# A change to a kernel

A Trainium2 kernel in Tile for eight cores. Each change is traced through the code before it is run; then its result is given, and at the end why.

## The inputs

From the reference program:

~~~python
D_MODEL = 1024
BATCH = 1
SEQ = 1024
DEPTH = 1
GRID_W = 64
CTX_LEN = 256
N_MIXERS = 2
A_HEADS = 4
A_DK = 128
A_DV = 256
N_DIR = 2
CHUNK = 64
D_FF = 2816
EPS = 1e-6
A_PROJ = 2 * A_HEADS * A_DK + A_HEADS * A_DV + D_MODEL + 2 * N_DIR * A_HEADS
N_A = sum(1 for i in range(DEPTH) if i % N_MIXERS == 0)
N_B = DEPTH - N_A
kernel_name = "hybrid_mlstm_shortconv_convglu_prefix_dit"
_drawn_inputs = setup_float32
def setup_float32(seed: int = 0) -> dict:
    key = jax.random.key(0)
    ks = jax.random.split(key, 24)
    nrm = lambda k, s, sc: jax.random.normal(k, s, jnp.float32) * sc
    D = D_MODEL
    b_i = nrm(ks[10], (N_A, N_DIR, A_HEADS), 0.1)
    b_f = jnp.linspace(3.0, 6.0, A_HEADS, dtype=jnp.float32) + nrm(ks[11], (N_A, N_DIR, A_HEADS), 0.1)
    a_b_gate = jnp.stack([b_i, b_f], axis=1).reshape(N_A, 2 * N_DIR * A_HEADS)
    return {
        "x": nrm(ks[0], (BATCH, SEQ, D), 1.0),
        "c": nrm(ks[1], (BATCH, D), 1.0),
        "ctx": nrm(ks[2], (BATCH, CTX_LEN, D), 1.0),
        "c_ctx": nrm(ks[3], (D,), 1.0),
        "w_mod": nrm(ks[4], (DEPTH, D, 6 * D), 0.5 * D ** -0.5),
        "b_mod": nrm(ks[5], (DEPTH, 6 * D), 0.02),
        "g_mix": 1.0 + nrm(ks[6], (DEPTH, D), 0.05),
        "g_ffn": 1.0 + nrm(ks[7], (DEPTH, D), 0.05),
        "a_w_in": nrm(ks[8], (N_A, D, A_PROJ), D ** -0.5),
        "a_b_gate": a_b_gate,
        "a_head_gain": 1.0 + nrm(ks[9], (N_A, A_HEADS * A_DV), 0.05),
        "a_w_out": nrm(ks[12], (N_A, A_HEADS * A_DV, D), (A_HEADS * A_DV) ** -0.5),
        "b_w_in": nrm(ks[13], (N_B, D, 3 * D), D ** -0.5),
        "b_w_conv": nrm(ks[14], (N_B, 3, D), 3 ** -0.5),
        "b_w_out": nrm(ks[15], (N_B, D, D), D ** -0.5),
        "f_w_up": nrm(ks[16], (DEPTH, D, 2 * D_FF), D ** -0.5),
        "f_w_conv": nrm(ks[17], (DEPTH, 3, D_FF), 3 ** -0.5),
        "f_b_conv": nrm(ks[18], (DEPTH, D_FF), 0.02),
        "f_w_down": nrm(ks[19], (DEPTH, D_FF, D), D_FF ** -0.5),
        "g_final": 1.0 + nrm(ks[20], (D,), 0.05),
    }
def setup_float32(seed=0):
    import zlib
    import numpy as np
    out = dict(_drawn_inputs(seed))
    spreads = {}
    factors = {'g_ffn': 3.643, 'a_head_gain': 6.609, 'f_b_conv': 8.0}
    for name, (base, spread) in spreads.items():
        noise = np.random.default_rng([zlib.crc32(name.encode()), seed]).standard_normal(out[name].shape)
        drawn = base * np.exp(spread * noise) if base else spread * noise
        out[name] = __import__('jax').numpy.asarray(drawn.astype(out[name].dtype))
    for name, factor in factors.items():
        out[name] = (out[name] * factor).astype(out[name].dtype)
    return out
def setup_inputs():
    return {k: jnp.asarray(v).astype(jnp.bfloat16) for k, v in setup_float32(0).items()}
~~~

## The kernel

This version passes the check below.

~~~python
import numpy as np
import concourse.bass as bass
from concourse import mybir
from concourse.replica_groups import get_cc_xor_peer_info
BF = mybir.dt.bfloat16
F32 = mybir.dt.float32
ALU = mybir.AluOpType
ACT = mybir.ActivationFunctionType
AX = mybir.AxisListType
P = 128
D = 1024
KD = 8
DFF = 2816
NF = 22
EPS = 1e-6
GROUPS = [list(range(8))]
BIG = 1.0e30
def input_shard_spec():
    return {}
def kernel(tc, ins, outs):
    nc = tc.nc
    out = outs[0]
    pid = nc.partition_id()
    half = pid % 2
    head = pid // 2
    x = ins["x"][0]
    ctxd = ins["ctx"][0]
    w_mod = ins["w_mod"][0]
    b_mod = ins["b_mod"]
    w_in = ins["a_w_in"][0]
    w_out = ins["a_w_out"][0]
    w_up = ins["f_w_up"][0]
    w_dn = ins["f_w_down"][0]
    tab = np.zeros((8, 4), np.float32)
    for k in range(8):
        h = k % 2
        tab[k] = [h, 1 - h, -BIG * (1 - h), -BIG * h]
    tab_d = nc.inline_tensor(tab, name="coretab")
    ii = np.arange(P)
    import ml_dtypes
    eye_d = nc.inline_tensor(np.eye(P).astype(ml_dtypes.bfloat16), name="eyetab")
    cst = np.zeros((P, 4, P), np.float32)
    cst[:, 0] = (ii[:, None] <= ii[None, :])
    cst[:, 1] = (ii[:, None] >= ii[None, :])
    cst[:, 2] = np.where(ii[:, None] <= ii[None, :], BIG, 0.0)
    cst[:, 3] = np.where(ii[:, None] >= ii[None, :], BIG, 0.0)
    cst_d = nc.inline_tensor(cst.reshape(P, 4 * P), name="csttab")
    sel = np.zeros((2, 2, P), np.float32)
    sel[0, 0] = -1.0
    sel[1, 1] = -1.0
    sel_d = nc.inline_tensor(sel.reshape(2, 2 * P).astype(ml_dtypes.bfloat16), name="seltab")
    from contextlib import ExitStack
    with ExitStack() as es:
        cp = es.enter_context(tc.sbuf_pool(name="cp", bufs=1))
        wp = es.enter_context(tc.sbuf_pool(name="wp", bufs=1))
        pp = es.enter_context(tc.psum_pool(name="pp", bufs=6))
        pg = es.enter_context(tc.psum_pool(name="pg", bufs=2))
        es1 = ExitStack()
        ep = es1.enter_context(tc.sbuf_pool(name="ep", bufs=1))
        es2 = ExitStack()
        e1 = es2.enter_context(tc.sbuf_pool(name="e1", bufs=1))
        def psb(shape, dt=F32):
            return pp.tile(shape, dt, name="ps", tag="ps")
        def pss(shape, dt=F32):
            return pg.tile(shape, dt, name="pss", tag="pss")
        ET = mybir.EngineType
        order_a = tc.manual_schedule(engines={ET.PE, ET.DVE, ET.Activation, ET.SP})
        order_a.__enter__()
        crow = e1.tile([16, P], BF, name="crow")
        nc.scalar.dma_start(out=crow[0:8, :], in_=ins["c"][0].rearrange("(k p) -> k p", p=P))
        nc.scalar.dma_start(out=crow[8:16, :], in_=ins["c_ctx"].rearrange("(k p) -> k p", p=P))
        nc.scalar.preload_act_table_set("natural_log_exp_and_others")
        wm1 = e1.tile([P, KD, 256], BF, name="wm1")
        nc.sync.dma_start(out=wm1[:], in_=w_mod[:, bass.ds(pid * 256, 256)].rearrange("(k p) c -> p k c", p=P))
        identb = cp.tile([P, P], BF, name="identb")
        nc.scalar.dma_start(out=identb[:], in_=eye_d[:])
        xl = e1.tile([P, 4, D], BF, name="xl")
        for c in range(4):
            nc.sync.dma_start(out=xl[:, c, :], in_=x[bass.ds(half * 512 + c * P, P), :])
        xc = e1.tile([P, 2, D], BF, name="xc")
        wz = e1.tile([P, 512], BF, name="wz")
        nc.vector.memset(wz[:], 1.0)
        onesf = cp.tile([P, P], F32, name="onesf")
        nc.vector.memset(onesf[:], 1.0)
        nones = cp.tile([4, P], F32, name="nones")
        nc.vector.memset(nones[:], -1.0)
        onesb = cp.tile([P, P], BF, name="onesb")
        nc.vector.memset(onesb[:], 1.0)
        zf = cp.tile([P, 8], F32, name="zf")
        nc.vector.memset(zf[:], 0.0)
        lf = ep.tile([P, 2, 8], F32, name="lf")
        nc.vector.memset(lf[:], 0.0)
        off = ep.tile([P, 2, 8], F32, name="off")
        nc.vector.memset(off[:], 0.0)
        epst = cp.tile([P, 2], F32, name="epst")
        nc.vector.memset(epst[:, 0:1], D * EPS)
        nc.vector.memset(epst[:, 1:2], EPS)
        negbig = cp.tile([2, 512], F32, name="negbig")
        nc.vector.memset(negbig[:], -BIG)
        vrow2 = ep.tile([56, P], BF, name="vrow2")
        nc.scalar.dma_start(out=vrow2[0:48, :], in_=b_mod[0].rearrange("(j p) -> j p", p=P))
        nc.scalar.dma_start(out=vrow2[48:56, :], in_=ins["g_mix"][0].rearrange("(f p) -> f p", p=P))
        ctab = cp.tile([P, 4], F32, name="ctab")
        nc.gpsimd.dma_start(out=ctab[:], in_=tab_d[bass.ds(pid, 1), :].broadcast_to([P, 4]))
        bgt = ep.tile([P, 16], BF, name="bgt")
        nc.gpsimd.dma_start(out=bgt[:], in_=ins["a_b_gate"][0:1, :].broadcast_to([P, 16]))
        selt = cp.tile([2, 2, P], BF, name="selt")
        nc.gpsimd.dma_start(out=selt[:].rearrange("p a b -> p (a b)"), in_=sel_d[:])
        identf_t = cp.tile([P, P], F32, name="identf_t")
        nc.vector.tensor_copy(out=identf_t[:], in_=identb[:])
        identf = identf_t[:]
        def warm(t, n):
            for _ in range(n):
                nc.tensor.matmul(t[:], lhsT=wz[:, 0:P], rhs=wz[:], start=True, stop=True)
        jk0 = pss([P, 512])
        warm(jk0, 6)
        cth = e1.tile([16, P], F32, name="cth")
        nc.scalar.activation(cth[:], crow[:], ACT.Exp, scale=-1.0)
        nc.scalar.activation(cth[:], cth[:], ACT.Ln, bias=1.0)
        nc.scalar.activation(cth[:], cth[:], ACT.Exp, scale=-1.0)
        csl = e1.tile([16, P], BF, name="csl")
        nc.vector.tensor_tensor(csl[:], crow[:], cth[:], ALU.mult)
        ps = pss([P, 16], BF)
        nc.tensor.transpose(ps[:], csl[:], identb[0:16, 0:16])
        scT = ep.tile([P, 2, KD], BF, name="scT")
        nc.vector.tensor_copy(out=scT[:].rearrange("p a k -> p (a k)"), in_=ps[:])
        psm = pss([P, 2, 2])
        for j in range(2):
            for k in range(KD):
                nc.tensor.matmul(psm[:, j, :], lhsT=wm1[:, k, j * P:(j + 1) * P], rhs=scT[:, :, k], start=(k == 0), stop=(k == KD - 1))
        m1c = e1.tile([P, 2, 2], F32, name="m1c")
        nc.vector.tensor_copy(out=m1c[:].rearrange("p i j -> p j i"), in_=psm[:])
        psr = pss([4, P])
        nc.tensor.transpose(psr[:], m1c[:].rearrange("p i j -> p (i j)"), identf)
        m1 = e1.tile([4, P], F32, name="m1")
        nc.vector.tensor_copy(out=m1[:], in_=psr[:])
        m1all = e1.tile([4, 8, P], F32, name="m1all")
        with tc.collective(replica_groups=GROUPS, shared_outs=[m1all[:]], sems=1, stream="m1") as cc:
            (recv,) = cc.sems
            inc = cc.remote_dma_broadcast_einops(m1all[:], m1[:], remote_sem=recv, repeat="R p f -> S p R f")
            cc.wait_inc(recv, inc, acquire=[m1all[:]])
        wg = ep.tile([P, KD, 16], BF, name="wg")
        nc.vector.tensor_copy(out=xc[0:1, 0, 0:1], in_=m1[0:1, 0:1])
        for c in range(2):
            nc.sync.dma_start(out=xc[:, c, :], in_=ctxd[c * P:(c + 1) * P, :])
        nc.sync.dma_start(out=wg[:], in_=w_in[:, 3072:3088].rearrange("(k p) c -> p k c", p=P))
        wkv = ep.tile([P, KD, 384], BF, name="wkv")
        nc.sync.dma_start(out=wkv[:, :, 0:128], in_=w_in[:, bass.ds(head * 128 + 512, 128)].rearrange("(k p) c -> p k c", p=P))
        nc.sync.dma_start(out=wkv[:, :, 128:384], in_=w_in[:, bass.ds(head * 256 + 1024, 256)].rearrange("(k p) c -> p k c", p=P))
        cstf = cp.tile([P, 4, P], F32, name="cstf")
        nc.sync.dma_start(out=cstf[:].rearrange("p a b -> p (a b)"), in_=cst_d[:])
        wq = ep.tile([P, KD, 128], BF, name="wq")
        nc.sync.dma_start(out=wq[:], in_=w_in[:, bass.ds(head * 128, 128)].rearrange("(k p) c -> p k c", p=P))
        wm2 = ep.tile([P, KD, 512], BF, name="wm2")
        nc.sync.dma_start(out=wm2[:], in_=w_mod[:, bass.ds(pid * 512 + 2048, 512)].rearrange("(k p) c -> p k c", p=P))
        wo = ep.tile([P, KD, 256], BF, name="wo")
        nc.sync.dma_start(out=wo[:], in_=w_in[:, bass.ds(head * 256 + 2048, 256)].rearrange("(k p) c -> p k c", p=P))
        gainB = ep.tile([P, 256], BF, name="gainB")
        nc.sync.dma_start(out=gainB[:], in_=ins["a_head_gain"][0:1, bass.ds(head * 256, 256)].broadcast_to([P, 256]))
        wout = wp.tile([P, KD, D], BF, name="wout")
        nc.sync.dma_start(out=wout[:, 0:4, :], in_=w_out[0:512, :].rearrange("(k p) c -> p k c", p=P))
        vrow = ep.tile([104, P], BF, name="vrow")
        xo = ep.tile([P, D], BF, name="xo")
        GRP = [(0, 3), (3, 7), (7, 11), (11, 15), (15, 19), (19, 22)]
        wup, wupg, wupv = [], [], []
        for gi, (a, b) in enumerate(GRP):
            wu = wp.tile([P, 2 * KD, (b - a) * P], BF, name=f"wu{gi}")
            wup.append(wu)
            wupg.append(wu[:, 0:KD, :])
            wupv.append(wu[:, KD:2 * KD, :])
        def load_g(gi):
            a, b = GRP[gi]
            nc.sync.dma_start(out=wupg[gi], in_=w_up[:, a * P:b * P].rearrange("(k p) c -> p k c", p=P))
        def load_v(gi):
            a, b = GRP[gi]
            nc.sync.dma_start(out=wupv[gi], in_=w_up[:, DFF + a * P:DFF + b * P].rearrange("(k p) c -> p k c", p=P))
        def load_up(gi):
            load_g(gi)
            load_v(gi)
        ss = e1.tile([P, 6], F32, name="ss")
        junk = e1.tile([P, D], BF, name="junk")
        junk2 = e1.tile([P, D], BF, name="junk2")
        junk3 = e1.tile([P, D], BF, name="junk3")
        rs = e1.tile([P, 6], F32, name="rs")
        xn = e1.tile([P, 6, D], BF, name="xn")
        src = [xl[:, 0, :], xl[:, 1, :], xl[:, 2, :], xl[:, 3, :], xc[:, 0, :], xc[:, 1, :]]
        def sq_act(i):
            nc.scalar.activation(junk[:], src[i], ACT.Square, accum_out=ss[:, i:i + 1])
        def sq_dve(i):
            nc.vector.scalar_tensor_tensor(junk2[:], src[i], 1.0, src[i], ALU.mult, ALU.mult, accum_out=ss[:, i:i + 1])
        def rstd(a, b):
            nc.scalar.activation(rs[:, a:b], ss[:, a:b], ACT.Ln, bias=epst[:, 0:1])
            nc.scalar.activation(rs[:, a:b], rs[:, a:b], ACT.Exp, scale=-0.5)
        def norm(i):
            nc.vector.tensor_scalar(xn[:, i, :], src[i], rs[:, i:i + 1], 32.0, ALU.mult, ALU.mult)
        hxT = ep.tile([P, KD, 768], BF, name="hxT")
        psv2 = pss([P, 56], BF)
        nc.tensor.transpose(psv2[:], vrow2[:], identb[0:56, 0:56])
        vec2 = cp.tile([P, 56], F32, name="vec2")
        nc.vector.tensor_copy(out=vec2[:], in_=psv2[:])
        jk = pss([P, 512])
        warm(jk, 5)
        pts = [psb([P, 2, 512], BF) for _ in range(4)]
        ptc = [psb([P, 4, 256], BF) for _ in range(2)]
        def tr(c):
            for k in range(KD):
                if c < 4:
                    nc.tensor.transpose(pts[k // 2][:, k % 2, c * P:(c + 1) * P], xn[:, c, k * P:(k + 1) * P], identb[:])
                else:
                    nc.tensor.transpose(ptc[k // 4][:, k % 4, (c - 4) * P:(c - 3) * P], xn[:, c, k * P:(k + 1) * P], identb[:])
        sq_act(0)
        rstd(0, 1)
        sq_dve(1)
        norm(0)
        tr(0)
        warm(jk, 2)
        sq_act(2)
        rstd(1, 3)
        norm(1)
        norm(2)
        tr(1)
        sq_act(3)
        rstd(3, 4)
        sq_dve(4)
        ps = pss([P, 8, 2, 2])
        for r in range(8):
            nc.tensor.transpose(ps[:, r, :, :].rearrange("p i j -> p (i j)"), m1all[:, r, :], identf[0:4, 0:4])
        tr(2)
        norm(3)
        tr(3)
        sq_act(5)
        rstd(4, 6)
        mod1 = cp.tile([P, 16, 2], F32, name="mod1")
        nc.vector.tensor_tensor(mod1[:].rearrange("p (r j) i -> p r j i", j=2), ps[:].rearrange("p r i j -> p r j i"), vec2[:, 0:16].rearrange("p (r j) -> p r j", j=2).unsqueeze(3).to_broadcast([P, 8, 2, 2]), ALU.add)
        A1 = cp.tile([P, 2, KD], F32, name="A1")
        for i in range(2):
            nc.vector.scalar_tensor_tensor(A1[:, i, :], mod1[:, 8:16, i], 1.0, vec2[:, 48:56], ALU.add, ALU.mult)
        bgh = ep.tile([P, 4], BF, name="bgh")
        nc.vector.tensor_copy(out=bgh[:], in_=bgt[:].rearrange("p (j h) -> p j h", h=4)[:, :, bass.ds(head, 1)].rearrange("p j h -> p (j h)"))
        norm(4)
        norm(5)
        jk3 = pss([P, 512])
        tr(4)
        tr(5)
        warm(jk3, 2)
        def ev_act(o, i, k, v):
            nc.scalar.activation(o, i, ACT.Identity, bias=mod1[:, k, v:v + 1], scale=A1[:, v, k:k + 1])
        def ev_dve(o, i, k, v):
            nc.vector.tensor_scalar(o, i, A1[:, v, k:k + 1], mod1[:, k, v:v + 1], ALU.mult, ALU.add)
        for k in range(KD):
            (ev_act if k // 2 in (0, 2) else ev_dve)(hxT[:, k, 0:512], pts[k // 2][:, k % 2, :], k, 0)
        for k in range(KD):
            (ev_act if k < 4 else ev_dve)(hxT[:, k, 512:768], ptc[k // 4][:, k % 4, :], k, 1)
        es2.close()
        e2 = es1.enter_context(tc.sbuf_pool(name="e2", bufs=1, reuse_waits="tile"))
        e3 = es1.enter_context(tc.sbuf_pool(name="e3", bufs=3, reuse_waits="tile"))
        Ks = ep.tile([P, 6, P], BF, name="Ks")
        Vs = ep.tile([P, 6, 257], BF, name="Vs")
        nc.gpsimd.memset(Vs[:, :, 256:257], 1.0)
        maskm = e2.tile([P, 2, P], BF, name="maskm")
        nc.gpsimd.tensor_copy(out=maskm[:], in_=cstf[:, 2:4, :])
        pks = {}
        def kv(i, ks=range(KD)):
            if i not in pks:
                pks[i] = psb([P, 384])
            for k in ks:
                nc.tensor.matmul(pks[i][:], lhsT=hxT[:, k, i * P:(i + 1) * P], rhs=wkv[:, k, :], start=(k == 0), stop=(k == KD - 1))
        def kv_out(i):
            nc.scalar.activation(Ks[:, i, :], pks[i][:, 0:128], ACT.Copy, scale=128.0 ** -0.5)
            nc.scalar.activation(Vs[:, i, 0:256], pks[i][:, 128:384], ACT.Copy)
        pgt = pss([P, 6, 16])
        def gates(tiles, ks):
            for q, k in enumerate(ks):
                for i in tiles:
                    nc.tensor.matmul(pgt[:, i, :], lhsT=hxT[:, k, i * P:(i + 1) * P], rhs=wg[:, k, :], start=(i == 0 and q == 0), stop=(q == KD - 1), skip_group_check=True)
        gates(range(4), (0, 2, 1, 3, 6, 4, 7, 5))
        kv(0)
        gates(range(4, 6), (4, 0, 5, 1, 6, 2, 7, 3))
        kv(1)
        gt = ep.tile([P, 6, 4], F32, name="gt")
        nc.vector.tensor_tensor(gt[:].unsqueeze(3), pgt[:].rearrange("p i (j h) -> p i j h", h=4)[:, :, :, bass.ds(head, 1)], bgh[:].unsqueeze(1).unsqueeze(3).to_broadcast([P, 6, 4, 1]), ALU.add)
        af = ep.tile([P, 6, 2], F32, name="af")
        nc.vector.scalar_tensor_tensor(af[:], gt[:, :, 2:4], -1.0, gt[:, :, 2:4], ALU.mult, ALU.max)
        nc.scalar.activation(af[:], af[:], ACT.Exp, scale=-1.0)
        nc.scalar.activation(af[:], af[:], ACT.Ln, bias=1.0)
        nc.vector.scalar_tensor_tensor(lf[:, 0, 0:4], gt[:, 0:4, 2], 0.0, af[:, 0:4, 0], ALU.min, ALU.subtract)
        nc.vector.scalar_tensor_tensor(lf[:, 1, 1:7], gt[:, :, 3], 0.0, af[:, :, 1], ALU.min, ALU.subtract)
        nc.vector.scalar_tensor_tensor(lf[:, 0, 5:7], gt[:, 4:6, 2], 0.0, af[:, 4:6, 0], ALU.min, ALU.subtract)
        nc.vector.tensor_tensor_scan(off[:, 0, 1:5], lf[:, 0, 0:4], zf[:, 0:4], 0.0, ALU.add, ALU.add)
        nc.vector.tensor_tensor_scan(off[:, 1, 3::-1], lf[:, 1, 4:0:-1], zf[:, 0:4], 0.0, ALU.add, ALU.add)
        nc.vector.tensor_copy(out=off[:, 0, 6:7], in_=lf[:, 0, 5:6])
        nc.vector.tensor_copy(out=off[:, 1, 5:6], in_=lf[:, 1, 6:7])
        nc.vector.tensor_add(off[:, :, 7:8], lf[:, :, 5:6], lf[:, :, 6:7])
        kv_out(0)
        pb = pss([P, 2, 8])
        nc.tensor.matmul(pb[:, 0, :], lhsT=cstf[:, 0, :], rhs=lf[:, 0, :], start=True, stop=False, skip_group_check=True)
        nc.tensor.matmul(pb[:, 1, :], lhsT=cstf[:, 1, :], rhs=lf[:, 1, :], start=False, stop=False, skip_group_check=True)
        nc.tensor.matmul(pb[:].rearrange("p d i -> p (d i)"), lhsT=onesf[:], rhs=off[:].rearrange("p d i -> p (d i)"), start=False, stop=True, skip_group_check=True)
        kv(2, range(4))
        av = ep.tile([P, 2, 6], F32, name="av")
        nc.vector.tensor_tensor(av[:, 0, 0:4], gt[:, 0:4, 0], pb[:, 0, 0:4], ALU.subtract)
        nc.vector.tensor_tensor(av[:, 1, :], gt[:, :, 1], pb[:, 1, 1:7], ALU.subtract)
        nc.vector.tensor_tensor(av[:, 0, 4:6], gt[:, 4:6, 0], pb[:, 0, 5:7], ALU.subtract)
        am = ep.tile([P, 4], F32, name="am")
        nc.vector.tensor_reduce(am[:, 0:2], av[:, :, 0:4], AX.X, ALU.max)
        nc.vector.tensor_reduce(am[:, 2:4], av[:, :, 4:6], AX.X, ALU.max)
        on_f, on_b = ctab[:, 0:1], ctab[:, 1:2]
        tmpc = ep.tile([P, 4], F32, name="tmpc")
        asel = ep.tile([P, 4], F32, name="asel")
        RG = ep.tile([P, 2, 2], F32, name="RG")
        nc.vector.tensor_copy(out=RG[:, 0, 1:2], in_=pb[:, 0, 4:5])
        nc.vector.tensor_copy(out=RG[:, 1, 1:2], in_=pb[:, 1, 0:1])
        gctx = ep.tile([P, 2], F32, name="gctx")
        nc.vector.tensor_copy(out=gctx[:], in_=pb[:, :, 7])
        nc.vector.tensor_scalar(tmpc[:], av[:, 0, 0:4], on_b, None, ALU.mult)
        nc.vector.scalar_tensor_tensor(asel[:], av[:, 1, 0:4], on_f, tmpc[:], ALU.mult, ALU.add)
        kv_out(1)
        avb = ep.tile([P, 2, 4], BF, name="avb")
        nc.vector.tensor_copy(out=avb[:], in_=av[:, :, 0:4])
        pam = pss([4, P])
        nc.tensor.transpose(pam[:], am[:], identf)
        par = psb([2, 512], BF)
        for c in range(4):
            nc.tensor.transpose(par[:, c * P:(c + 1) * P], avb[:, :, c], identb[:])
        psm2 = psb([P, 4])
        for j in range(4):
            for k in range(KD):
                nc.tensor.matmul(psm2[:, j:j + 1], lhsT=wm2[:, k, j * P:(j + 1) * P], rhs=scT[:, 0, k:k + 1], start=(k == 0), stop=(k == KD - 1))
        mx = ep.tile([4, 1], F32, name="mx")
        nc.vector.tensor_reduce(mx[:], pam[:], AX.X, ALU.max)
        dg = ep.tile([4, 4], F32, name="dg")
        nc.vector.tensor_scalar(dg[:], identf[0:4, 0:4], mx[:], None, ALU.mult)
        pmx = pss([P, 4])
        nc.tensor.matmul(pmx[:], lhsT=nones[:], rhs=dg[:], start=True, stop=True)
        kv(2, range(4, 8))
        kv(3)
        nc.vector.tensor_copy(out=RG[:, :, 0], in_=pmx[:, 0:2])
        sumr = ep.tile([P, 2], F32, name="sumr")
        tm2 = ep.tile([P, 2], F32, name="tm2")
        nc.vector.tensor_scalar(tm2[:], RG[:, 0, :], on_b, None, ALU.mult)
        nc.vector.scalar_tensor_tensor(sumr[:], RG[:, 1, :], on_f, tm2[:], ALU.mult, ALU.add)
        nR4 = ep.tile([P, 2], F32, name="nR4")
        nc.vector.tensor_scalar(nR4[:], pmx[:, 2:4], 0.0, None, ALU.min)
        sall = ep.tile([1, 8, 2], F32, name="sall")
        with tc.collective(replica_groups=GROUPS, shared_outs=[sall[:]], sems=1, stream="sc") as cc:
            (recv,) = cc.sems
            inc = cc.remote_dma_broadcast_einops(sall[:], sumr[0:1, :], remote_sem=recv, repeat="R p f -> S p R f")
            cc.wait_inc(recv, inc, acquire=[sall[:]])
        wst = ep.tile([P, 4], F32, name="wst")
        nc.scalar.activation(wst[:], asel[:], ACT.Exp, bias=sumr[:, 0:1])
        nc.vector.tensor_copy(out=wout[0:1, 4:5, 0:1], in_=sumr[0:1, 0:1].unsqueeze(1))
        nc.sync.dma_start(out=wout[:, 4:8, :], in_=w_out[512:1024, :].rearrange("(k p) c -> p k c", p=P))
        load_g(0)
        nc.sync.dma_start(out=vrow[0:66, :], in_=ins["f_w_conv"][0].rearrange("a (f p) -> (a f) p", p=P))
        nc.sync.dma_start(out=vrow[66:88, :], in_=ins["f_b_conv"][0].rearrange("(f p) -> f p", p=P))
        nc.sync.dma_start(out=vrow[88:96, :], in_=ins["g_ffn"][0].rearrange("(f p) -> f p", p=P))
        nc.sync.dma_start(out=vrow[96:104, :], in_=ins["g_final"].rearrange("(f p) -> f p", p=P))
        xrw = x.rearrange("(r w) d -> r w d", w=64)
        nc.sync.dma_start(out=xo[:], in_=xrw[:, bass.ds(pid * 8, 8), :])
        kv_out(2)
        kv_out(3)
        Kw = e2.tile([P, 4, P], BF, name="Kw")
        MX = e2.tile([2, 2, 512], BF, name="MX")
        Et = e2.tile([P, 2, 2560], BF, name="Et")
        def W(d, c):
            return Et[:, d, c * 512:(c + 1) * 512]
        Ein = e2.tile([P, 2, 512], BF, name="Ein")
        Qin = e2.tile([P, 2, 512], BF, name="Qin")
        pMs = {}
        def decay(d):
            for c in range(4):
                lo, hi = (c * P, 512) if d == 0 else (0, (c + 1) * P)
                nc.scalar.activation(W(d, c)[:, lo:hi], pMs[d][:, lo:hi], ACT.Exp, bias=av[:, d, c:c + 1])
        def mask(d):
            dv = Et[:, d, :].rearrange("p (c t) -> p c t", t=640)[:, :, 0:P]
            nc.vector.tensor_tensor(dv, dv, maskm[:, d, :].unsqueeze(1).to_broadcast([P, 4, P]), ALU.min)
        def bmax(d):
            pMs[d] = pss([P, 512])
            nc.tensor.matmul(pMs[d][:], lhsT=selt[:, d, :], rhs=MX[:, d, :], start=True, stop=True)
        nc.vector.tensor_tensor_scan(MX[:, 1, ::-1], par[:, ::-1], negbig[:], -BIG, ALU.max, ALU.max)
        m2c = ep.tile([P, 4], F32, name="m2c")
        nc.vector.tensor_copy(out=m2c[:], in_=psm2[:])
        for c in range(4):
            nc.vector.tensor_scalar(Kw[:, c, :], Ks[:, c, :], wst[:, c:c + 1], None, ALU.mult)
        nc.vector.tensor_tensor_scan(MX[:, 0, :], par[:], negbig[:], -BIG, ALU.max, ALU.max)
        psr2 = pss([4, P])
        nc.tensor.transpose(psr2[:], m2c[:], identf)
        bmax(1)
        pq = psb([P, 512])
        pkt = psb([P, 512], BF)
        for k in range(KD):
            nc.tensor.matmul(pq[:], lhsT=wq[:, k, :], rhs=hxT[:, k, 0:512], start=(k == 0), stop=(k == KD - 1))
        for c in range(4):
            nc.tensor.transpose(pkt[:, c * P:(c + 1) * P], Ks[:, c, :], identb[:])
        m2 = ep.tile([4, P], F32, name="m2")
        sp_ = ep.tile([1, 2], F32, name="sp_")
        partner = head * 2 + 1 - half
        nc.vector.tensor_copy(out=m2[:], in_=psr2[:])
        nc.vector.tensor_copy(out=sp_[:], in_=sall[:, bass.ds(partner, 1), :].rearrange("p a b -> p (a b)"))
        decay(1)
        wcx = ep.tile([P, 2, 2], F32, name="wcx")
        for d in range(2):
            nc.scalar.activation(wcx[:, d, :], av[:, d, 4:6], ACT.Exp, bias=nR4[:, d:d + 1])
        QT = e2.tile([P, 512], BF, name="QT")
        nc.scalar.activation(QT[:], pq[:], ACT.Copy)
        KT = e2.tile([P, 512], BF, name="KT")
        nc.scalar.activation(KT[:], pkt[:], ACT.Copy)
        bmax(0)
        psp = psb([P, 2])
        nc.tensor.matmul(psp[:, 0:1], lhsT=nones[0:1, :], rhs=sp_[:, 0:1], start=True, stop=True)
        nc.tensor.matmul(psp[:, 1:2], lhsT=onesf[0:1, :], rhs=sp_[:, 1:2], start=True, stop=True)
        pst = psb([P, 257])
        for c in range(4):
            nc.tensor.matmul(pst[:], lhsT=Kw[:, c, :], rhs=Vs[:, c, :], start=(c == 0), stop=(c == 3))
        Cown = e2.tile([P, 260], BF, name="Cown")
        nc.gpsimd.memset(Cown[:, 257:260], 0.0)
        bcum = ep.tile([P, 2, 4], F32, name="bcum")
        nc.vector.tensor_tensor(bcum[:].rearrange("p d i -> p i d"), gt[:, 0:4, 0:2], av[:, :, 0:4].rearrange("p d i -> p i d"), ALU.subtract)
        Rce = ep.tile([P, 2], F32, name="Rce")
        nc.vector.tensor_sub(Rce[:], gctx[:], nR4[:])
        mask(1)
        pSs = [psb([P, 512]) for _ in range(4)]
        for c in range(4):
            nc.tensor.matmul(pSs[c][:], lhsT=KT[:, c * P:(c + 1) * P], rhs=QT[:], start=True, stop=True)
        nc.scalar.activation(Cown[:, 0:257], pst[:], ACT.Copy)
        Cpar = e2.tile([P, 257], BF, name="Cpar")
        with tc.collective(replica_groups=GROUPS, shared_outs=[Cpar[:]], sems=1, stream="st") as cc:
            (recv,) = cc.sems
            for arm in tc.SwitchCoreId([mybir.EngineType.Pool], n=128):
                peer = get_cc_xor_peer_info(arm.logical, 1, node_id_4=arm.node_id_4)
                cc.remote_dma(Cpar[:], Cown[:, 0:257], remote_sem=recv, pid=peer.peer_pid, routing_id=peer.peer_routing_id, dma_engine_mask=peer.peer_dma_mask)
                cc.wait_inc(recv, peer.peer_dma_mask.bit_count(), acquire=[Cpar[:]])
        nc.scalar.activation(wupv[0][0:1, 0:1, 0:1], Cown[0:1, 0:1].unsqueeze(1), ACT.Copy)
        load_v(0)
        load_up(1)
        load_g(2)
        m2all = ep.tile([4, 8, P], F32, name="m2all")
        with tc.collective(replica_groups=GROUPS, shared_outs=[m2all[:]], sems=1, stream="m2") as cc:
            (recv,) = cc.sems
            inc = cc.remote_dma_broadcast_einops(m2all[:], m2[:], remote_sem=recv, repeat="R p f -> S p R f")
            cc.wait_inc(recv, inc, acquire=[m2all[:]])
        RP = ep.tile([P, 2], F32, name="RP")
        gP = ep.tile([P, 2], F32, name="gP")
        nc.vector.scalar_tensor_tensor(RP[:], ctab[:, 0:2], psp[:, 0:1], ctab[:, 2:4], ALU.mult, ALU.add)
        nc.vector.tensor_scalar(gP[:], ctab[:, 0:2], psp[:, 1:2], None, ALU.mult)
        Rm = ep.tile([P, 2], F32, name="Rm")
        nc.vector.tensor_max(Rm[:], Rce[:], RP[:])
        nR = ep.tile([P, 2], F32, name="nR")
        nc.vector.scalar_tensor_tensor(nR[:], Rm[:], -1.0, gP[:], ALU.mult, ALU.subtract)
        es_ = ep.tile([P, 2, 4], F32, name="es_")
        for d in (1, 0):
            nc.scalar.activation(es_[:, d, :], av[:, d, 0:4], ACT.Exp, bias=nR[:, d:d + 1])
        Rin = ep.tile([P, 2], F32, name="Rin")
        nc.vector.tensor_add(Rin[:], Rm[:], gP[:])
        cw = ep.tile([P, 2, 2], F32, name="cw")
        nc.vector.tensor_sub(cw[:, 0, :], Rce[:], Rm[:])
        nc.vector.tensor_sub(cw[:, 1, :], RP[:], Rm[:])
        def score(d, c):
            lo, hi = (c * P, 512) if d == 0 else (0, (c + 1) * P)
            nc.vector.scalar_tensor_tensor(W(d, c)[:, lo:hi], W(d, c)[:, lo:hi], es_[:, d, c:c + 1], pSs[c][:, lo:hi], ALU.min, ALU.mult)
        decay(0)
        kv(4)
        pfl = psb([P, 2, 4, 2], BF)
        for d in range(2):
            for c in range(4):
                nc.tensor.transpose(pfl[:, d, c, :], MX[:, d, c * P:(c + 1) * P], identb[0:2, 0:2])
        kv_out(4)
        score(1, 0)
        score(1, 1)
        score(1, 2)
        score(1, 3)
        mask(0)
        score(0, 0)
        score(0, 1)
        score(0, 2)
        score(0, 3)
        kv(5)
        for d in range(2):
            nc.scalar.activation(Ein[:, d, :], pMs[d][:], ACT.Exp, bias=Rin[:, d:d + 1])
        kv_out(5)
        flo = ep.tile([P, 2, 4], F32, name="flo")
        for d in range(2):
            nc.vector.tensor_scalar(Ein[:, d, :], Ein[:, d, :], 1.0, None, ALU.min)
            nc.gpsimd.tensor_tensor(Qin[:, d, :], Ein[:, d, :], QT[:], ALU.mult)
        Kcw = e2.tile([P, 2, 2, P], BF, name="Kcw")
        def kcw(c2):
            for d in range(2):
                nc.vector.tensor_scalar(Kcw[:, d, c2, :], Ks[:, 4 + c2, :], wcx[:, d, c2:c2 + 1], None, ALU.mult)
        kcw(0)
        kcw(1)
        for d in range(2):
            nc.vector.tensor_scalar(flo[:, d, :], pfl[:, d, :, d], Rin[:, d:d + 1], -1.0, ALU.max, ALU.mult)
        nc.vector.tensor_tensor(flo[:], flo[:], bcum[:], ALU.subtract)
        nc.scalar.activation(cw[:], cw[:], ACT.Exp)
        nc.scalar.activation(flo[:], flo[:], ACT.Exp)
        pos = {}
        def oproj(q):
            pos[q] = psb([P, 2, 256])
            for c in range(2):
                for k in range(KD):
                    nc.tensor.matmul(pos[q][:, c, :], lhsT=hxT[:, k, (q * 2 + c) * P:(q * 2 + c + 1) * P], rhs=wo[:, k, :], start=(k == 0), stop=(k == KD - 1))
        sg = e2.tile([P, 4, 256], F32, name="sg")
        def sig(q):
            s_ = sg[:, 2 * q:2 * q + 2, :]
            nc.scalar.activation(s_, pos[q][:], ACT.Exp, scale=-1.0)
            nc.scalar.activation(s_, s_, ACT.Ln, bias=1.0)
            nc.scalar.activation(s_, s_, ACT.Exp, scale=-1.0)
            nc.gpsimd.tensor_tensor(s_, s_, gainB[:].unsqueeze(1).to_broadcast([P, 2, 256]), ALU.mult)
        oproj(0)
        Cctx = e2.tile([P, 2, 257], F32, name="Cctx")
        pcx = [psb([P, 257]) for _ in range(2)]
        for d in range(2):
            for c in range(2):
                nc.tensor.matmul(pcx[d][:], lhsT=Kcw[:, d, c, :], rhs=Vs[:, 4 + c, :], start=(c == 0), stop=(c == 1))
            nc.scalar.activation(Cctx[:, d, :], pcx[d][:], ACT.Copy, scale=cw[:, 0, d:d + 1])
        Cin = e2.tile([P, 2, 257], BF, name="Cin")
        for d in range(2):
            nc.vector.scalar_tensor_tensor(Cin[:, d, :], Cpar[:], cw[:, 1, d:d + 1], Cctx[:, d, :], ALU.mult, ALU.add)
        oproj(1)
        sig(0)
        sig(1)
        den = ep.tile([P, 4, 2], F32, name="den")
        hs = ep.tile([P, 4], F32, name="hs")
        yp = e2.tile([P, 4, 256], BF, name="yp")
        yall = e2.tile([64, 8, 256], BF, name="yall")
        pns, pds, hhs, hts = {}, {}, {}, {}
        def pv(j):
            pds[j] = pss([P, 2])
            pns[j] = psb([P, 2, 256])
            for d in range(2):
                ws = [(W(d, c)[:, j * P:(j + 1) * P], Vs[:, c, :]) for c in (range(0, j + 1) if d == 0 else range(j, 4))]
                ws.append((Qin[:, d, j * P:(j + 1) * P], Cin[:, d, :]))
                for q, (w_, v_) in enumerate(ws):
                    nc.tensor.matmul(pds[j][:, d:d + 1], lhsT=w_, rhs=v_[:, 256:257], start=(q == 0), stop=(q == len(ws) - 1))
            for d in range(2):
                ws = [(W(d, c)[:, j * P:(j + 1) * P], Vs[:, c, :]) for c in (range(0, j + 1) if d == 0 else range(j, 4))]
                ws.append((Qin[:, d, j * P:(j + 1) * P], Cin[:, d, :]))
                for q, (w_, v_) in enumerate(ws):
                    nc.tensor.matmul(pns[j][:, d, :], lhsT=w_, rhs=v_[:, 0:256], start=(q == 0), stop=(q == len(ws) - 1))
        def r_den(j):
            nc.vector.tensor_tensor(den[:, j, :], pds[j][:], flo[:, :, j], ALU.max)
            nc.vector.scalar_tensor_tensor(den[:, j, :], pds[j][:], -1.0, den[:, j, :], ALU.mult, ALU.max)
            nc.vector.reciprocal(den[:, j, :], den[:, j, :])
            hts[j] = e3.tile([P, 256], F32, name="ht")
            nc.scalar.activation(hts[j][:], pns[j][:, 0, :], ACT.Copy, scale=den[:, j, 0:1])
        def r_h(j):
            hhs[j] = e3.tile([P, 256], F32, name="hh")
            nc.vector.scalar_tensor_tensor(hhs[j][:], pns[j][:, 1, :], den[:, j, 1:2], hts[j][:], ALU.mult, ALU.add)
            nc.scalar.activation(hts[j][:], hhs[j][:], ACT.Square, accum_out=hs[:, j:j + 1])
            nc.scalar.activation(hs[:, j:j + 1], hs[:, j:j + 1], ACT.Ln, scale=1.0 / 256, bias=epst[:, 1:2])
            nc.scalar.activation(hs[:, j:j + 1], hs[:, j:j + 1], ACT.Exp, scale=-0.5)
        def r_y(j):
            nc.vector.scalar_tensor_tensor(yp[:, j, :], hhs[j][:], hs[:, j:j + 1], sg[:, j, :], ALU.mult, ALU.mult)
        pv(0)
        pv(1)
        r_den(0)
        pv(2)
        r_den(1)
        r_h(0)
        pv(3)
        r_den(2)
        r_h(1)
        r_y(0)
        r_den(3)
        r_h(2)
        r_h(3)
        r_y(1)
        r_y(2)
        r_y(3)
        pxo = psb([P, KD, P], BF)
        for k in range(KD):
            nc.tensor.transpose(pxo[:, k, :], xo[:, k * P:(k + 1) * P], identb[:])
        psv = pss([P, 104], BF)
        nc.tensor.transpose(psv[:], vrow[:], identb[0:104, 0:104])
        pm2 = pss([P, 32])
        for r in range(8):
            nc.tensor.transpose(pm2[:, r * 4:(r + 1) * 4], m2all[:, r, :], identf[0:4, 0:4])
        jk2 = psb([P, 512])
        for _ in range(10):
            nc.tensor.matmul(jk2[:], lhsT=identb[:], rhs=QT[:], start=True, stop=True)
        with tc.collective(replica_groups=GROUPS, shared_outs=[yall[:]], sems=1, stream="y") as cc:
            (recv,) = cc.sems
            tot = 0
            for rho in range(8):
                j, r = rho // 2, rho % 2
                tot += cc.remote_dma_broadcast_einops(yall[rho * 8:(rho + 1) * 8, :, :], yp[r * 64:(r + 1) * 64, j, :], remote_sem=recv, rearrange="R (S w) c -> S w R c")
            cc.wait_inc(recv, tot, acquire=[yall[:]])
        vec = cp.tile([P, 104], F32, name="vec")
        mod2 = cp.tile([P, 32], F32, name="mod2")
        A2 = cp.tile([P, KD], F32, name="A2")
        gf = cp.tile([P, KD], F32, name="gf")
        xoT = cp.tile([P, KD, P], BF, name="xoT")
        nc.vector.tensor_copy(out=vec[:], in_=psv[:])
        nc.vector.tensor_tensor(mod2[:], pm2[:], vec2[:, 16:48], ALU.add)
        nc.vector.scalar_tensor_tensor(A2[:], mod2[:, 16:24], 1.0, vec[:, 88:96], ALU.add, ALU.mult)
        nc.vector.tensor_scalar(A2[:], A2[:], 32.0, None, ALU.mult)
        nc.vector.tensor_scalar(gf[:], vec[:, 96:104], 32.0, None, ALU.mult)
        nc.scalar.activation(xoT[:], pxo[:], ACT.Copy)
        nc.vector.tensor_copy(out=wupv[2][0:1, 0:1, 0:1], in_=yp[0:1, 3:4, 0:1])
        load_v(2)
        for gi in range(3, 6):
            load_up(gi)
        ypT = cp.tile([P, KD, P], BF, name="ypT")
        for hp in range(2):
            pyt = psb([P, 4, P], BF)
            for h2_ in range(2):
                for jj in range(2):
                    for hf in range(2):
                        h = hp * 2 + h2_
                        nc.tensor.transpose(pyt[:, 2 * h2_ + jj, hf * 64:(hf + 1) * 64], yall[:, 2 * h + hf, jj * P:(jj + 1) * P], identb[0:64, 0:64])
            if hp == 0:
                nc.vector.tensor_copy(out=ypT[:, 0:4, :], in_=pyt[:])
            else:
                nc.scalar.activation(ypT[:, 4:8, :], pyt[:], ACT.Copy)
        order_a.__exit__(None, None, None)
        es1.close()
        fp = es.enter_context(tc.sbuf_pool(name="fp", bufs=1, reuse_waits="tile"))
        fw = es.enter_context(tc.sbuf_pool(name="fw", bufs=2, reuse_waits="tile"))
        wdn = fp.tile([P, NF, D], BF, name="wdn")
        for a in range(0, NF, 4):
            b = min(NF, a + 4)
            nc.sync.dma_start(out=wdn[:, a:b, :], in_=w_dn[a * P:b * P, :].rearrange("(k p) c -> p k c", p=P))
        order_b = tc.manual_schedule(engines={ET.PE, ET.DVE, ET.Activation})
        order_b.__enter__()
        x1 = fp.tile([P, KD, P], F32, name="x1")
        xa = fp.tile([P, KD, P + 1], BF, name="xa")
        sq = fp.tile([P, KD, P], BF, name="sq")
        dgf = fp.tile([P, KD, P], BF, name="dgf")
        for n in range(KD):
            nc.gpsimd.tensor_tensor(dgf[:, n, :], identb[:], gf[:, n:n + 1].to_broadcast([P, P]), ALU.mult)
        nc.vector.tensor_copy(out=xa[:, :, P], in_=mod2[:, 8:16])
        pss2 = psb([P, P])
        for n in range(KD):
            py = psb([P, P])
            for kc in range(KD):
                nc.tensor.matmul(py[:], lhsT=wout[:, kc, n * P:(n + 1) * P], rhs=ypT[:, kc, :], start=(kc == 0), stop=(kc == KD - 1))
            nc.vector.scalar_tensor_tensor(x1[:, n, :], py[:], mod2[:, n:n + 1], xoT[:, n, :], ALU.mult, ALU.add)
            nc.scalar.activation(sq[:, n, :], x1[:, n, :], ACT.Square)
            nc.vector.tensor_scalar(xa[:, n, 0:P], x1[:, n, :], A2[:, n:n + 1], None, ALU.mult)
            if n > 1:
                nc.tensor.matmul(pss2[:], lhsT=onesb[:], rhs=sq[:, n - 2, :], start=(n == 2), stop=False)
        n0 = GRP[0][1]
        pg0 = psb([P, n0, P + 1])
        pv0 = psb([P, n0, P + 1])
        for k in range(KD):
            for pt_, w_ in ((pg0, wupg[0]), (pv0, wupv[0])):
                for jj in range(n0):
                    nc.tensor.matmul(pt_[:, jj, :], lhsT=w_[:, k, jj * P:(jj + 1) * P], rhs=xa[:, k, :], start=(k == 0 and jj == 0), stop=(k == KD - 1), skip_group_check=True)
            if k in (1, 2):
                nc.tensor.matmul(pss2[:], lhsT=onesb[:], rhs=sq[:, KD - 3 + k, :], start=False, stop=(k == 2))
        rst = fp.tile([P, P], F32, name="rst")
        rstb = fp.tile([P, P], BF, name="rstb")
        nc.scalar.activation(rst[:], pss2[:], ACT.Ln, bias=epst[:, 0:1])
        nc.scalar.activation(rst[:], rst[:], ACT.Exp, scale=-0.5)
        nc.vector.tensor_copy(out=rstb[:], in_=rst[:])
        h2 = fp.tile([P, KD, P], BF, name="h2")
        for n in range(0, KD, 2):
            t = fw.tile([P, 2, P], BF, name="h2t")
            nc.vector.tensor_tensor(t[:], xa[:, n:n + 2, 0:P], rstb[:].unsqueeze(1).to_broadcast([P, 2, P]), ALU.mult)
            nc.vector.tensor_scalar(h2[:, n, :], t[:, 0, :], mod2[:, 8 + n:9 + n], None, ALU.add)
            nc.scalar.activation(h2[:, n + 1, :], t[:, 1, :], ACT.Identity, bias=mod2[:, 9 + n:10 + n])
        u = fp.tile([P, NF, P], BF, name="u")
        gv0 = fp.tile([P, 2, n0, P], F32, name="gv0")
        for gi, (a, b) in enumerate(GRP):
            nj = b - a
            def up(pt_, w_, jj, k):
                nc.tensor.matmul(pt_[:, jj, :], lhsT=w_[:, k, jj * P:(jj + 1) * P], rhs=h2[:, k, :], start=(k == 0), stop=(k == KD - 1))
            if gi == 0:
                for q, pt_ in enumerate((pg0, pv0)):
                    bc = fp.tile([P, n0, 1], F32, name=f"bc{q}")
                    nc.vector.tensor_copy(out=bc[:], in_=pt_[:, :, P:P + 1])
                    nc.vector.tensor_tensor(gv0[:, q, :, :], pt_[:, :, 0:P], rst[:].unsqueeze(1).to_broadcast([P, n0, P]), ALU.mult)
                    nc.vector.tensor_tensor(gv0[:, q, :, :], gv0[:, q, :, :], bc[:].to_broadcast([P, n0, P]), ALU.add)
                pgate, pval = gv0[:, 0], gv0[:, 1]
            else:
                pgate = psb([P, 4, P])
                pval = psb([P, 4, P])
                for jj in range(nj):
                    for k in range(KD):
                        up(pgate, wupg[gi], jj, k)
                for jj in range(nj):
                    for k in range(KD):
                        up(pval, wupv[gi], jj, k)
            cv = fw.tile([P, 4, P], F32, name="cv")
            for jj in range(nj):
                f = a + jj
                nc.scalar.activation(cv[:, jj, :], pgate[:, jj, :], ACT.Identity, bias=vec[:, 66 + f:67 + f], scale=vec[:, 22 + f:23 + f])
            for jj in range(nj):
                f = a + jj
                nc.vector.scalar_tensor_tensor(cv[:, jj, 8:128], pgate[:, jj, 0:120], vec[:, f:f + 1], cv[:, jj, 8:128], ALU.mult, ALU.add)
            for jj in range(nj):
                f = a + jj
                nc.vector.scalar_tensor_tensor(cv[:, jj, 0:120], pgate[:, jj, 8:128], vec[:, 44 + f:45 + f], cv[:, jj, 0:120], ALU.mult, ALU.add)
            sl = fw.tile([P, 4, P], BF, name="sl")
            nc.scalar.activation(sl[:, 0:nj, :], cv[:, 0:nj, :], ACT.Silu)
            nc.vector.tensor_tensor(u[:, a:b, :], pval[:, 0:nj, :], sl[:, 0:nj, :], ALU.mult)
        nc.scalar.preload_act_table_set("natural_log_exp_and_others")
        x2 = fp.tile([P, KD, P], BF, name="x2")
        sq2 = fp.tile([P, KD, P], BF, name="sq2")
        PART = [(0, 12), (12, 16)]
        ov = out[0].rearrange("(r k w) d -> r w k d", r=16, k=8)
        NB = 12
        pfs = [psb([P, 2, P]) for _ in range(4)]
        for ns in (range(0, 4), range(4, 8)):
            for f in range(NB):
                for n in ns:
                    nc.tensor.matmul(pfs[n // 2][:, n % 2, :], lhsT=wdn[:, f, n * P:(n + 1) * P], rhs=u[:, f, :], start=(f == 0 and n % 2 == 0), stop=False, skip_group_check=True)
        prows = [pss([(r1 - r0) * 8, 1]) for r0, r1 in PART]
        pots = {}
        def dn_mm(hf, n):
            ts = slice(PART[hf][0] * 8, PART[hf][1] * 8)
            pf = pfs[n // 2]
            for f in range(NB, NF):
                nc.tensor.matmul(pf[:, n % 2, ts], lhsT=wdn[:, f, n * P:(n + 1) * P], rhs=u[:, f, ts], start=False, stop=(f == NF - 1), skip_group_check=True)
        def dn_ev(hf, n0_):
            ts = slice(PART[hf][0] * 8, PART[hf][1] * 8)
            pf = pfs[n0_ // 2]
            for n in (n0_, n0_ + 1):
                nc.vector.scalar_tensor_tensor(x2[:, n, ts], pf[:, n % 2, ts], mod2[:, 24 + n:25 + n], x1[:, n, ts], ALU.mult, ALU.add)
            nc.scalar.activation(sq2[:, n0_:n0_ + 2, ts], x2[:, n0_:n0_ + 2, ts], ACT.Square)
        def dn_tr(hf, n):
            ts = slice(PART[hf][0] * 8, PART[hf][1] * 8)
            if n % 4 == 0:
                pots[hf, n // 4] = psb([ts.stop - ts.start, 512])
            nc.tensor.matmul(pots[hf, n // 4][:, (n % 4) * P:(n % 4 + 1) * P], lhsT=x2[:, n, ts], rhs=dgf[:, n, :], start=True, stop=True)
            nc.tensor.matmul(prows[hf][:], lhsT=sq2[:, n, ts], rhs=onesb[:, 0:1], start=(n == 0), stop=(n == KD - 1))
        def dn_out(hf):
            r0, r1 = PART[hf]
            nt = (r1 - r0) * 8
            prow = prows[hf]
            rst3 = fp.tile([nt, 1], F32, name=f"rst3{hf}")
            nc.scalar.activation(rst3[:], prow[:], ACT.Ln, bias=epst[0:nt, 0:1])
            nc.scalar.activation(rst3[:], rst3[:], ACT.Exp, scale=-0.5)
            oall = wup[hf + 1][0:nt].rearrange("p (a b) c -> p a (b c)", b=2)
            of = oall[:, 0, :]
            nc.vector.tensor_scalar(of[:, 0:512], pots[hf, 0][:], rst3[:], None, ALU.mult)
            nc.scalar.activation(of[:, 512:1024], pots[hf, 1][:], ACT.Copy, scale=rst3[:])
            with tc.collective(replica_groups=GROUPS, shared_outs=[oall[:, 1:8, :]], sems=1, stream=f"o{hf}") as cc:
                (recv,) = cc.sems
                for arm in tc.SwitchCoreId([mybir.EngineType.Pool], n=128):
                    rank = arm.logical % 8
                    if rank:
                        root = get_cc_xor_peer_info(arm.logical, rank, node_id_4=arm.node_id_4)
                        cc.remote_dma(oall[:, rank, :], of, remote_sem=recv, pid=root.peer_pid, routing_id=root.peer_routing_id, dma_engine_mask=root.peer_dma_mask)
                    else:
                        cc.wait_entry_barrier(synchronizes=[])
                        tot = sum(get_cc_xor_peer_info(arm.logical + k, k, node_id_4=arm.node_id_4).peer_dma_mask.bit_count() for k in range(1, 8))
                        cc.wait_inc(recv, tot, acquire=[oall[:, 1:8, :]])
            for r in range(r0, r1):
                nc.sync.dma_start(out=ov[r], in_=oall[(r - r0) * 8:(r - r0 + 1) * 8, :, :])
        seq = [(hf, n) for hf in range(2) for n in range(0, KD, 2)]
        for q, (hf, n) in enumerate(seq):
            dn_mm(hf, n)
            dn_mm(hf, n + 1)
            dn_ev(hf, n)
            if q:
                h_, n_ = seq[q - 1]
                dn_tr(h_, n_)
                dn_tr(h_, n_ + 1)
                if (h_, n_) == (0, KD - 2):
                    dn_out(0)
        dn_tr(1, KD - 2)
        dn_tr(1, KD - 1)
        dn_out(1)
        order_b.__exit__(None, None, None)
~~~

## The check

Each version is built for the chip and then run in the instruction-level simulator with its race detector on. The run must end, and the outputs must be finite and agree with the reference within bounds. A version can fail by a data race, a semaphore race, a deadlock, NaN or inf, wrong values, a read of memory that it has not written, or a refusal by the build. The simulator fills memory that was never written with NaN and refuses most reads of bytes that still belong to an earlier tile. Tile gives a tile its slot at its first write; tiles of one tag take their slots in the order in which the code first writes them, while other ready work may be reordered; a deadlock over slots is found when the kernel is built. The race detector takes semaphore waits and drains, with what follows from them, as order. Queue order serves between TensorE's matmuls and transposes, except in the row-tile case below; on another engine it does not order a compute instruction's write after an earlier compute instruction's read, whatever the distance. It also counts as data races, when nothing orders them, two engines on one PSUM bank and 32-partition quadrant, reads included; two matmuls from different row tiles of one tiling mode into one bank and quadrant; and two Pool instructions in which different Q7 cores both read or both write the same 16 partitions, the cores being counted from each operand's start partition. A wait on an engine's compute instruction covers its earlier compute instructions. Most reads of SBUF or PSUM bytes last written under another tensor's name are refused, padding included.

## Change 1, to the kernel above

~~~diff
--- before.py
+++ after.py
@@ -348,9 +348,11 @@
             cc.wait_inc(recv, inc, acquire=[sall[:]])
         wst = ep.tile([P, 4], F32, name="wst")
         nc.scalar.activation(wst[:], asel[:], ACT.Exp, bias=sumr[:, 0:1])
-        nc.vector.tensor_copy(out=wout[0:1, 4:5, 0:1], in_=sumr[0:1, 0:1].unsqueeze(1))
-        nc.sync.dma_start(out=wout[:, 4:8, :], in_=w_out[512:1024, :].rearrange("(k p) c -> p k c", p=P))
+        nc.sync.dma_start(out=wout[:, 4:6, :], in_=w_out[512:768, :].rearrange("(k p) c -> p k c", p=P))
+        nc.vector.tensor_copy(out=wout[0:1, 6:7, 0:1], in_=sumr[0:1, 0:1].unsqueeze(1))
+        nc.sync.dma_start(out=wout[:, 6:8, :], in_=w_out[768:1024, :].rearrange("(k p) c -> p k c", p=P))
         load_g(0)
+        load_v(0)
         nc.sync.dma_start(out=vrow[0:66, :], in_=ins["f_w_conv"][0].rearrange("a (f p) -> (a f) p", p=P))
         nc.sync.dma_start(out=vrow[66:88, :], in_=ins["f_b_conv"][0].rearrange("(f p) -> f p", p=P))
         nc.sync.dma_start(out=vrow[88:96, :], in_=ins["g_ffn"][0].rearrange("(f p) -> f p", p=P))
@@ -395,7 +397,8 @@
         m2 = ep.tile([4, P], F32, name="m2")
         sp_ = ep.tile([1, 2], F32, name="sp_")
         partner = head * 2 + 1 - half
-        nc.vector.tensor_copy(out=m2[:], in_=psr2[:])
+        m2f = ep.tile([4, P], F32, name="m2f")
+        nc.vector.tensor_copy(out=m2f[:], in_=psr2[:])
         nc.vector.tensor_copy(out=sp_[:], in_=sall[:, bass.ds(partner, 1), :].rearrange("p a b -> p (a b)"))
         decay(1)
         wcx = ep.tile([P, 2, 2], F32, name="wcx")
@@ -430,10 +433,9 @@
                 peer = get_cc_xor_peer_info(arm.logical, 1, node_id_4=arm.node_id_4)
                 cc.remote_dma(Cpar[:], Cown[:, 0:257], remote_sem=recv, pid=peer.peer_pid, routing_id=peer.peer_routing_id, dma_engine_mask=peer.peer_dma_mask)
                 cc.wait_inc(recv, peer.peer_dma_mask.bit_count(), acquire=[Cpar[:]])
-        nc.scalar.activation(wupv[0][0:1, 0:1, 0:1], Cown[0:1, 0:1].unsqueeze(1), ACT.Copy)
-        load_v(0)
+        nc.scalar.activation(wupg[1][0:1, 0:1, 0:1], Cown[0:1, 0:1].unsqueeze(1), ACT.Copy)
         load_up(1)
-        load_g(2)
+        load_up(2)
         m2all = ep.tile([4, 8, P], F32, name="m2all")
         with tc.collective(replica_groups=GROUPS, shared_outs=[m2all[:]], sems=1, stream="m2") as cc:
             (recv,) = cc.sems
@@ -455,6 +457,7 @@
         cw = ep.tile([P, 2, 2], F32, name="cw")
         nc.vector.tensor_sub(cw[:, 0, :], Rce[:], Rm[:])
         nc.vector.tensor_sub(cw[:, 1, :], RP[:], Rm[:])
+        nc.vector.tensor_copy(out=m2[:], in_=m2f[:])
         def score(d, c):
             lo, hi = (c * P, 512) if d == 0 else (0, (c + 1) * P)
             nc.vector.scalar_tensor_tensor(W(d, c)[:, lo:hi], W(d, c)[:, lo:hi], es_[:, d, c:c + 1], pSs[c][:, lo:hi], ALU.min, ALU.mult)
@@ -567,6 +570,7 @@
         r_y(1)
         r_y(2)
         r_y(3)
+        nc.vector.tensor_copy(out=wupg[3][0:1, 0:1, 0:1], in_=yp[0:1, 3:4, 0:1])
         pxo = psb([P, KD, P], BF)
         for k in range(KD):
             nc.tensor.transpose(pxo[:, k, :], xo[:, k * P:(k + 1) * P], identb[:])
@@ -596,8 +600,6 @@
         nc.vector.tensor_scalar(A2[:], A2[:], 32.0, None, ALU.mult)
         nc.vector.tensor_scalar(gf[:], vec[:, 96:104], 32.0, None, ALU.mult)
         nc.scalar.activation(xoT[:], pxo[:], ACT.Copy)
-        nc.vector.tensor_copy(out=wupv[2][0:1, 0:1, 0:1], in_=yp[0:1, 3:4, 0:1])
-        load_v(2)
         for gi in range(3, 6):
             load_up(gi)
         ypT = cp.tile([P, KD, P], BF, name="ypT")
@@ -664,7 +666,8 @@
         for gi, (a, b) in enumerate(GRP):
             nj = b - a
             def up(pt_, w_, jj, k):
-                nc.tensor.matmul(pt_[:, jj, :], lhsT=w_[:, k, jj * P:(jj + 1) * P], rhs=h2[:, k, :], start=(k == 0), stop=(k == KD - 1))
+                first = k == 0 and (jj == 0 or gi != 1)
+                nc.tensor.matmul(pt_[:, jj, :], lhsT=w_[:, k, jj * P:(jj + 1) * P], rhs=h2[:, k, :], start=first, stop=(k == KD - 1), skip_group_check=(gi == 1))
             if gi == 0:
                 for q, pt_ in enumerate((pg0, pv0)):
                     bc = fp.tile([P, n0, 1], F32, name=f"bc{q}")
@@ -675,12 +678,19 @@
             else:
                 pgate = psb([P, 4, P])
                 pval = psb([P, 4, P])
-                for jj in range(nj):
+                if gi == 1:
                     for k in range(KD):
-                        up(pgate, wupg[gi], jj, k)
-                for jj in range(nj):
-                    for k in range(KD):
-                        up(pval, wupv[gi], jj, k)
+                        for jj in range(nj):
+                            up(pgate, wupg[gi], jj, k)
+                        for jj in range(nj):
+                            up(pval, wupv[gi], jj, k)
+                else:
+                    for jj in range(nj):
+                        for k in range(KD):
+                            up(pgate, wupg[gi], jj, k)
+                    for jj in range(nj):
+                        for k in range(KD):
+                            up(pval, wupv[gi], jj, k)
             cv = fw.tile([P, 4, P], F32, name="cv")
             for jj in range(nj):
                 f = a + jj
@@ -697,9 +707,9 @@
         nc.scalar.preload_act_table_set("natural_log_exp_and_others")
         x2 = fp.tile([P, KD, P], BF, name="x2")
         sq2 = fp.tile([P, KD, P], BF, name="sq2")
-        PART = [(0, 12), (12, 16)]
+        PART = [(0, 8), (8, 16)]
         ov = out[0].rearrange("(r k w) d -> r w k d", r=16, k=8)
-        NB = 12
+        NB = 16
         pfs = [psb([P, 2, P]) for _ in range(4)]
         for ns in (range(0, 4), range(4, 8)):
             for f in range(NB):
~~~

### Trace

1. The diff, in order.
   - `wout[:, 4:8, :]` is split into loads of `4:6` and `6:8`, and the one-element DVE write moves to `wout[0:1, 6:7, 0:1]`.
   - `load_v(0)` moves up, next to `load_g(0)`.
   - A new tile `m2f` [4, P] F32 takes the copy of `psr2`. `m2` loses that copy.
   - The ACT one-element write goes to `wupg[1]` instead of `wupv[0]`. `load_g(2)` becomes `load_up(2)`.
   - `nc.vector.tensor_copy(out=m2[:], in_=m2f[:])` is added after the `cw` subtractions.
   - The DVE one-element write goes to `wupg[3]`, right after `r_y(3)`. The write to `wupv[2]` and its `load_v(2)` are removed.
   - For `gi == 1` the up projection runs k outermost, with a single start per bank.
   - `PART` becomes (0, 8), (8, 16), and `NB` becomes 16.

2. The `wout` split: rows 512:768 are 256 rows, so k = 2 and they fill blocks 4:6. Rows 768:1024 fill 6:8. Together with 0:4 all eight blocks are written. The DVE write touches block 6 only, shape [1,1,1] from `sumr[0:1, 0:1].unsqueeze(1)`, and the second DMA overwrites it afterwards in the code. Both go through the tile `wout`, so Tile adds the write-after-write wait. The loads are complete and the place closes.

3. The `wu` loads: does every half still get loaded once? g0 and v0 come by `load_g(0)` and `load_v(0)`. Group 1 comes by `load_up(1)`, group 2 by `load_up(2)`, groups 3 to 5 by the loop `range(3, 6)`. Removing `load_v(2)` is matched by `load_up(2)`. The element in `wupg[1]` is written by ACT before the load of group 1 and then overwritten. Its source `Cown[0:1, 0:1]` was written by `nc.scalar.activation(Cown[:, 0:257], pst[:], ACT.Copy)`.

4. The `wupg[3]` element: its source `yp[0:1, 3:4, 0:1]` is written by `r_y(3)`, the line just before. It is a DVE read after a DVE write, and Tile emits the semaphore; both operands are in SBUF. `load_up(3)` follows and overwrites the element. Nothing is left over here.

5. `m2`, first half. The code now reads `m2f = ep.tile([4, P], F32, name="m2f")` and `nc.vector.tensor_copy(out=m2f[:], in_=psr2[:])`. `psr2` was written by the transpose of `m2c`, so `m2f` holds good data, four partitions of 512 bytes each. `m2` itself is declared just above with `ep.tile`, which gives it no slot and no contents. Where is its first write now?

6. The order of the lines naming `m2` is as follows. After `load_up(2)` comes `m2all = ep.tile(...)`, then the collective with stream "m2", containing `inc = cc.remote_dma_broadcast_einops(m2all[:], m2[:], remote_sem=recv, repeat="R p f -> S p R f")` and `cc.wait_inc(recv, inc, acquire=[m2all[:]])`. Then `RP`, `gP`, `Rm`, `nR`, `es_`, `Rin`, `cw` are computed. Only after `nc.vector.tensor_sub(cw[:, 1, :], RP[:], Rm[:])` comes `nc.vector.tensor_copy(out=m2[:], in_=m2f[:])`. Does the collective stand elsewhere in the new version? The hunks leave it in place as context, above the added line.

7. What does that order mean for dependencies? Tile derives read-after-write from the access history at the moment an instruction is traced. When the broadcast is traced, the history of `m2` holds no write, so no edge from the copy to the broadcast can exist. The later copy becomes a write after that read, which orders the copy behind the broadcast, the opposite of what the data needs. `tc.manual_schedule` over PE, DVE, ACT and SP does not turn a later-traced write into an earlier one either.

8. Is there another writer of those bytes under the name `m2`? The lines that name it are the `ep.tile` line, the broadcast and the new copy. `m1` is a separate tile in `e1`, and `m2c` and `m2f` are separate tiles in `ep`. So the broadcast takes as source 4 × 512 bytes that no instruction has written under that name. The simulator has NaN there, or bytes of an earlier tile, and `m2` has not even had a first write to give it a slot. If the read were let through, `m2all` would feed `pm2`, then `mod2`, then everything in the second half.

9. The `gi == 1` interleave: `pgate` and `pval` are each [P, 4, P] F32, 2048 bytes, one bank. At k=0, jj=0 start clears the bits of the bank. jj=1, 2, 3 at k=0 have start False, find clear bits and overwrite, as the Trainium skill's PSUM page states for a matmul without first_mm. At k=1 to 7 every column set adds, with stop at k=7. `pval` has its own bank and its own start. Groups 2 to 5 keep `first = k == 0` per jj, with complete k loops per jj. First writes of the two tiles stay in tag order, and the earlier readers of `pg0` and `pv0` stand before them. The place is correct.

10. `PART` and `NB`: hf=0 has ts 0:64 and hf=1 has ts 64:128. `pots` are [64, 512] F32, one bank each; `prows` are [64, 1]. `oall` is `wup[1][0:64]` or `wup[2][0:64]`, [64, 8, 1024] after the rearrange of 16 × 512. Output rows r 0..7 use partitions 0:64 in eights, and r 8..15 the same for the second half, so each r is written once. The main accumulation takes f = 0..15 and `dn_mm` takes f = 16..21; 22 terms in all. `u` up to f=15 lies in group (15, 19), written earlier. The counts of `psb` and `pss` tiles do not change.

11. Ranking: steps 2, 3, 4, 9 and 10 close. Steps 5 to 8 leave a source that is read before its only write, on every schedule, because the order is fixed by the code. The forecast is that the run fails first on the broadcast reading `m2` before it is written. A refusal at build for a tile with no write is the next possibility, and NaN travelling on from `m2all` after that.

Verdict before the run: it reads memory that it has not written, or goes out of bounds (chance of passing: 3 in 100).

### Result

The version read memory that it had not written, or went out of bounds.

~~~text
concourse.bass_interp.WorkerFailure: Worker process crashed during simulation: 1 (exit code 1), 4 (exit code 1), 5 (exit code 1), 6 (exit code 1)
Worker 1 raised RuntimeError: Attempt to read data for sbuf tensor m2_610 (id: 82) accessed memory that's uninitialized
(The other workers' errors are in this exception's `raised`, and on stderr.)
~~~

## Trying a fix

Steps 5 to 8 found the fault: uninitialized `m2_610` is tile `m2`, which the stream "m2" broadcast reads above its only write, the copy from `m2f`. A repair that keeps `m2` as the source must trace copy before broadcast. Moving `m2all` and its collective below the copy keeps the change's late copy after `cw`; hoisting the copy would undo that placement.

~~~diff
--- before.py
+++ after.py
@@ -437,9 +437,4 @@
         load_up(1)
         load_up(2)
-        m2all = ep.tile([4, 8, P], F32, name="m2all")
-        with tc.collective(replica_groups=GROUPS, shared_outs=[m2all[:]], sems=1, stream="m2") as cc:
-            (recv,) = cc.sems
-            inc = cc.remote_dma_broadcast_einops(m2all[:], m2[:], remote_sem=recv, repeat="R p f -> S p R f")
-            cc.wait_inc(recv, inc, acquire=[m2all[:]])
         RP = ep.tile([P, 2], F32, name="RP")
         gP = ep.tile([P, 2], F32, name="gP")
@@ -459,4 +454,9 @@
         nc.vector.tensor_sub(cw[:, 1, :], RP[:], Rm[:])
         nc.vector.tensor_copy(out=m2[:], in_=m2f[:])
+        m2all = ep.tile([4, 8, P], F32, name="m2all")
+        with tc.collective(replica_groups=GROUPS, shared_outs=[m2all[:]], sems=1, stream="m2") as cc:
+            (recv,) = cc.sems
+            inc = cc.remote_dma_broadcast_einops(m2all[:], m2[:], remote_sem=recv, repeat="R p f -> S p R f")
+            cc.wait_inc(recv, inc, acquire=[m2all[:]])
         def score(d, c):
             lo, hi = (c * P, 512) if d == 0 else (0, (c + 1) * P)
~~~

The broadcast now follows a traced write of `m2`, so it waits for that copy. Its reader, the `pm2` transposes, stands far below. The lines it passes hold only DVE and ACT work, none of which needs `m2all`, so no wait cycle arises, and no tile is added to the space total. What remains is a second fault in the other edits that the early stop hid; their printed counts and bank starts close. Chance of passing: 88 in 100.

The patched version passed the check.

The pass confirms that the broadcast's source is now written before it is read, and that the change's other edits pass with it; the patched version was not run on a chip. The patch cures the fault and adds no spare order. It gives up the collective's place above the `RP` to `cw` lines. Hoisting the `m2` copy above the collective would also mend it, at the cost of the late copy.

## Why change 1 failed

The deciding rule comes in two parts. The check's rule, which the message applies, is that most reads of SBUF or PSUM bytes need an earlier write of those bytes under the same tile's name; Tile's rule is that, of the writes to a tile, a read waits only for those traced before it. In the first passing kernel, `nc.vector.tensor_copy(out=m2[:], in_=psr2[:])` stood before the collective and protected it. A chip would be harmed too (not run): stale bytes would reach `m2all`, then `pm2` and `mod2`.

The trace in hindsight. The forecast was right. Steps 6 to 8 decided it and hold. The result settles step 11's doubt between a build refusal and a failing run: the kernel built, and the simulator refused the read. The patched version keeps the regrouped loads, the `gi == 1` interleave and the new `PART` and `NB`, and the check accepts them together. Step 10's statement that tile counts do not change holds by the printed lines: four `pots` and two `prows` in both.

To carry over. When a change moves the write of a buffer later, look for every reader, a collective's send source included, that still stands before the new place. In Tile the order in which the code is traced decides which side waits.
